# A change to a kernel

A Trainium2 kernel in raw Bass. Each change is traced through the code before it is run; then its result is given, and at the end why.

## The inputs

From the reference program:

~~~python
D_MODEL = 1024
BATCH = 1
SEQ = 512
DEPTH = 1
GLA_HEADS = 4
GLA_DK = D_MODEL // 2 // GLA_HEADS
GLA_DV = D_MODEL // GLA_HEADS
GLA_QK_W = GLA_HEADS * GLA_DK
GLA_V_W = GLA_HEADS * GLA_DV
GLA_GATE_RANK = 16
GLA_GATE_NORMALIZER = 16.0
GLA_LOG_GATE_MIN = -0.5
GLA_CHUNK = 64
SWA_HEADS = 8
SWA_KV_HEADS = 2
SWA_HEAD_DIM = 128
SWA_Q_W = SWA_HEADS * SWA_HEAD_DIM
SWA_KV_W = SWA_KV_HEADS * SWA_HEAD_DIM
SWA_WINDOW = 128
SWA_BLOCK = 128
ROPE_THETA = 10000.0
D_FF = -(-8 * D_MODEL // (3 * 256)) * 256
NORM_EPS = 1e-6
IN_SPLITS = (GLA_QK_W, GLA_QK_W, GLA_V_W, GLA_V_W, GLA_GATE_RANK, GLA_GATE_RANK,
             SWA_Q_W, SWA_KV_W, SWA_KV_W, D_MODEL, D_MODEL)
D_IN = sum(IN_SPLITS)
MEM_LEN = 256
DA_HEADS = 8
DA_HEAD_DIM = 64
DA_QK = DA_HEADS * 2 * DA_HEAD_DIM
DA_V = DA_HEADS * 2 * DA_HEAD_DIM
Q_BLOCK = 128
SSD_EXPAND = 2
SSD_INNER = SSD_EXPAND * D_MODEL
SSD_HEAD_DIM = 64
SSD_HEADS = SSD_INNER // SSD_HEAD_DIM
SSD_GROUPS = 4
SSD_STATE = 128
def setup_inputs(seed=0):
    out = dict(first_inputs(seed))
    for name, value in second_inputs(seed + 1).items():
        if name != "x":
            out[name + "_2"] = value
    return out
def setup_inputs(seed=0):
    import zlib
    import numpy as np
    out = dict(_drawn_inputs(seed))
    spreads = {}
    factors = {'gla_gate_bias_fwd': 8.0,
     'gla_gate_bias_bwd': 8.0,
     'gla_out_norm_g': 5.75,
     'swa_q_norm_g': 8.0,
     'swa_k_norm_g': 8.0,
     'swa_sinks': 8.0,
     'norm_ffn_g': 2.925,
     'ffn1_pre_g_2': 4.055,
     'ffn1_post_g_2': 5.74,
     'mix_pre_g_2': 2.84,
     'mix_post_g_2': 4.493,
     'b_gate_2': 8.0,
     'da_lambda_q1_2': 4.701,
     'da_lambda_k1_2': 8.0,
     'da_subln_g_2': 20.886,
     'ssd_conv_b_2': 4.117,
     'ssd_norm_g_2': 15.7,
     'xa_pre_g_2': 5.467,
     'xa_post_g_2': 25.931,
     'mem_norm_g_2': 3.531,
     'ffn2_pre_g_2': 40.06,
     'ffn2_post_g_2': 200.0,
     'ssd_D_2': 8.0}
    for name, (base, spread) in spreads.items():
        noise = np.random.default_rng([zlib.crc32(name.encode()), seed]).standard_normal(out[name].shape)
        drawn = base * np.exp(spread * noise) if base else spread * noise
        out[name] = __import__('jax').numpy.asarray(drawn.astype(out[name].dtype))
    for name, factor in factors.items():
        out[name] = (out[name] * factor).astype(out[name].dtype)
    return out
~~~

## The kernel

This version passes the check below. Parts that the changes do not touch are left out, as marked.

~~~python
from contextlib import ExitStack
import numpy as np
import concourse.bass as bass
from concourse import mybir
F32 = mybir.dt.float32
F32R = mybir.dt.float32r
ACT = mybir.ActivationFunctionType
ALU = mybir.AluOpType
AX = mybir.AxisListType.X
P = 128
S = 512
D = 1024
KC = D // P
EPS = 1e-6
SUBLN_EPS = 1e-5
EXP_LN_SET = "natural_log_exp_and_others"
# ... lines 17 to 22 left out
SSD_GROUPS, SSD_HEADS, SSD_P, SSD_STATE = 4, 32, 64, 128
# ... lines 24 to 27 left out
LINE = 32
def small_layout():
    cols, at = {}, 0
# ... lines 31 to 40 left out
        cols[name] = (at, n)
# ... lines 42 to 46 left out
def alloc(nc, ctx, c):
    def sb(name, shape, dt=F32):
        return ctx.enter_context(nc.sbuf_tensor(name, shape, dt))
    c.x = sb("x_res", [P, KC, S])
    c.h_hi = sb("h_hi", [P, KC, S], F32R)
    c.h_lo = sb("h_lo", [P, KC, S], F32R)
# ... lines 53 to 61 left out
    c.acc = [ctx.enter_context(nc.psum_tensor(f"acc{i}", [P, S], F32)) for i in range(2)]
    c.loaded = [ctx.enter_context(nc.semaphore(f"w_loaded{i}")) for i in range(2)]
    c.hi_done = ctx.enter_context(nc.semaphore("w_hi_done"))
    c.lo_done = ctx.enter_context(nc.semaphore("w_lo_done"))
# ... lines 66 to 71 left out
    at = SMALL[name][0] + k
# ... lines 73 to 80 left out
def stream_loads(c, sp, stream, following, after=None):
# ... lines 82 to 117 left out
def multiply_tile(c, pe, i, k0, t, parts, cols=slice(0, S), norm=None, between=None, keep=False):
    wait_bank_free(c, pe, i, t)
    first_chunk = 0
    for p, source in enumerate(parts):
        k = k0 + p
        chunks = c.stream.units[k % c.stream.n][0]
        pe.wait_ge(c.lo_done, c.unit + i * c.stream.n + k + 1)
        for j in range(chunks):
            if norm is not None:
                norm.ready(pe, first_chunk + j)
            mm = multiply_chunk(c, pe, k, t, j, source, cols, p == 0 and j == 0, p == len(parts) - 1 and j == chunks - 1)
            if j == chunks - 1 and not keep:
                mm.then_inc(c.used, 1)
            if between is not None:
                between(first_chunk + j)
        first_chunk += chunks
# ... lines 134 to 165 left out
    sb = lambda name, shape, dt=F32: ctx.enter_context(c.nc.sbuf_tensor(tag + name, shape, dt))
    ps = lambda name: ctx.enter_context(c.nc.psum_tensor(tag + name, [P, S], F32))
    sem = lambda name: ctx.enter_context(c.nc.semaphore(tag + name))
# ... lines 169 to 176 left out
    def __init__(self, c, ctx, gain, in_bank, places=None):
        sb, ps, sem = local(c, ctx)
# ... lines 179 to 183 left out
        self.places = places
        self.total, self.log_done, self.rstd_done, self.normed_done, self.hi_done = (
            sem("total"), sem("log_done"), sem("rstd_done"), sem("normed"), sem("h_hi"))
        self.lo_done = [sem("h_lo_even"), sem("h_lo_odd")]
# ... lines 188 to 226 left out
        sb, ps, sem = local(c, ctx)
        self.x, self.hi, self.lo, self.chunks = x, hi, lo, x.shape[1]
        self.hi_done, self.lo_done = sem("split_hi"), [sem("split_lo_even"), sem("split_lo_odd")]
# ... lines 230 to 243 left out
class MemoryNorm:
    def __init__(self, c, ctx, gain, source, hi, lo):
        sb, ps, sem = local(c, ctx)
        self.c, self.gain, self.source, self.hi, self.lo = c, gain, source, hi, lo
        self.mem, self.sq = sb("mem", [P, KC, MEM]), sb("mem_sq", [P, KC, MEM])
        self.rstd, self.mean = sb("mem_rstd", [P, MEM]), ps("mem_mean")
        self.loaded, self.steps, self.total, self.log_done, self.rstd_done, self.hi_done = (
            sem("mem_in"), sem("mem_steps"), sem("mem_total"), sem("mem_log"), sem("mem_rstd"), sem("mem_hi"))
    def on_sync(self, sp):
        sp.dma_start(self.mem[:], self.source).then_inc(self.loaded, 16)
    def on_gpsimd(self, pool):
        n = [0]
        def step(ins):
            n[0] += 1
            ins.then_inc(self.steps, 1)
            pool.wait_ge(self.steps, n[0])
# ... lines 260 to 282 left out
        sb, ps, sem = local(c, ctx)
# ... lines 284 to 286 left out
        self.hi_done, self.lo_done = sem("h_hi"), sem("h_lo")
# ... lines 288 to 302 left out
        at = t
# ... lines 304 to 320 left out
        self.done, self.first = done, first
# ... lines 322 to 334 left out
        sb, ps, sem = local(c, ctx)
# ... lines 336 to 457 left out
def post_norm_stage(c, y, gain, halved, store=None):
    nc = c.nc
    with ExitStack() as ctx:
        sb, ps, sem = local(c, ctx)
        rstd, part, sq = sb("rstd", [P, S]), sb("part", [P, 4, S]), sb("sq", [P, 2, S])
# ... lines 463 to 515 left out
def front_stage(c, ctx, inputs, gate_inputs, y_hi, y_lo):
    sb, ps, sem = local(c, ctx)
    x_in, small_in, ones_in, ident_in = inputs
    w_lr, up_in, keep_in, masks_in = gate_inputs
    H = GLA_HEADS
# ... lines 521 to 527 left out
    v_tok = sb("v_tok", [P, NT, 2 * P])
# ... lines 529 to 542 left out
        sem("low"), sem("lr"), sem("z"), sem("clamped"), sem("softplus"), sem("gate_scaled"), sem("cum"))
# ... lines 544 to 574 left out
    def _(pe):
        raw = [(y_hi, y_lo)]
        h = [(c.h_hi, c.h_lo)]
        def unit(i, u):
            multiply_tile(c, pe, 0, 6 * i + u, 6 * i + u, raw if i == 0 else h,
                          norm=Ready(h_lo_done, 0) if (i, u) == (1, 0) else None)
        def low():
# ... lines 582 to 698 left out
    def _(act):
# ... lines 700 to 747 left out
        def y_split(i):
# ... lines 749 to 829 left out
    def _(dve):
# ... lines 831 to 843 left out
        def norm(k):
# ... lines 845 to 886 left out
        def mask(i):
# ... lines 888 to 892 left out
        def make_states(i):
            dve.wait_ge(kv_done, i + 1)
            kv = lambda bank, half: b[bank][:, half * 2 * P:(half + 1) * 2 * P]
            steps = (((0, None, kv(2, 0)), (1, 1, kv(2, 1)), (2, 2, kv(3, 0))),
# ... lines 897 to 913 left out
        def y_split(i):
# ... lines 915 to 1009 left out
class Attention:
    def __init__(self, c, ctx, keys, maps, dv, scale, bias, turns=2, places=None):
        sb, ps, sem = local(c, ctx)
        self.c, self.keys, self.maps, self.dv, self.scale, self.bias = c, keys, maps, dv, scale, bias
        self.width = max(n for _, n in keys) * P
        self.at = []
        at = 0
# ... lines 1017 to 1022 left out
            places = ([[sb(f"s{par}_{m}", [P, at * P]) for m in range(maps)] for par in range(2)], sb("pt", [P, at, P]))
        self.s, self.pt = places
# ... lines 1025 to 1042 left out
    def score_tile(self, pe, g, j, parts):
        n, m = divmod(j, self.maps)
        first, count = self.keys[n]
# ... lines 1046 to 1091 left out
    def outputs(self, pe, g, v_tok):
        pe.wait_ge(self.pt_done, self.turns + (g + 1) * NT)
        pe.wait_ge(self.y_free, (g + 1) * self.dv)
        for e in range(self.dv):
            for n in range(NT):
                first, count = self.keys[n]
# ... lines 1098 to 1103 left out
        sb, ps, sem = local(c, ctx)
# ... lines 1105 to 1135 left out
def swa_stage(c, ctx, y_hi, y_lo, tables, y_gla, part):
    sb, ps, sem = local(c, ctx)
    bias, cos, sin, rot = sb("bias", [P, 3 * P]), sb("cos", [P, S]), sb("sin", [P, S]), sb("rot", [P, P])
    keys = swa_keys()
# ... lines 1140 to 1144 left out
    v, v_tok, sink_exp = sb("v", [P, S]), sb("v_tok", [P, NT, P]), sb("sink_exp", [P, 2, NT])
# ... lines 1146 to 1150 left out
    v_turned, v_done, sink_done, hi_done, chain, sinks_in = (
# ... lines 1152 to 1345 left out
def gated_stage(c, ctx, branches, per, prior, out_hi, out_lo, out, gate_bias=None, whole=None):
    sb, ps, sem = local(c, ctx)
    sig, total, term = sb("sig", [P, S]), sb("total", [P, 2, S]), sb("term", [P, S])
    sum_done, hi_done, lo_done, chain = sem("sum"), sem("hi"), sem("lo"), sem("vector_chain")
# ... lines 1350 to 1352 left out
    split = Split(c, ctx, *whole) if whole is not None else None
# ... lines 1354 to 1374 left out
    def _(act):
# ... lines 1376 to 1378 left out
        def body(i, last):
            for t, b, u, a in tiles():
# ... lines 1381 to 1388 left out
                if b == nb - 1 and out_hi is not None:
                    act.wait_ge(sum_done, per * i + t + 1)
                    act.activation(out_hi[:, bass.ds(per * i + t, 1), :], total[:, t % 2, :],
                                   ACT.Copy).then_inc(hi_done, 1)
        rounds_of(c, act, body)
    @block.vector
    def _(dve):
        if split is not None:
            split.on_vector(dve)
        def body(i, last):
            n = [0]
            for t, b, u, a in tiles():
# ... lines 1401 to 1406 left out
                if b == 0 and before is None:
                    dve.tensor_tensor(whole, sig[:], c.acc[1][:], ALU.mult).then_inc(c.acc_free[1], 1)
                    final = None
                else:
                    dve.tensor_tensor(term[:], sig[:], c.acc[1][:], ALU.mult).then_inc(c.acc_free[1], 1)
# ... lines 1412 to 1416 left out
                if b == nb - 1:
# ... lines 1418 to 1421 left out
                    if out_hi is not None:
                        at = bass.ds(per * i + t, 1)
                        dve.wait_ge(hi_done, per * i + t + 1)
                        dve.tensor_tensor(out_lo[:, at, :], total[:, t % 2, :], out_hi[:, at, :].bitcast(F32),
                                          ALU.subtract).then_inc(lo_done, 1)
                        dve.wait_ge(lo_done, per * i + t + 1)
        rounds_of(c, dve, body)
LAM_INIT = 0.2
GH = SSD_HEADS // SSD_GROUPS
SUM, MINUS_SUM, DT, TO_END, WHOLE = range(5)
class SsdSteps:
    def __init__(self, c, ctx, tok, scratch, w_dt, keep_in, last_in, banks, places):
        H = SSD_HEADS
        sb, ps, sem = local(c, ctx)
        self.c, self.tok, self.scratch, self.sources = c, tok, scratch, (w_dt, keep_in[0:H, :], last_in)
# ... lines 1437 to 1442 left out
        self.tables_in, self.hi_done, self.lo_done, self.projected = (
            sem("tables"), sem("hi"), sem("lo"), sem("projected"))
# ... lines 1445 to 1452 left out
    def store(self, sp):
        sp.wait_ge(self.dve_done, 9)
        sp.dma_start(self.scratch.rearrange("g j h s -> (g j h) s"), self.sums[:]).then_inc(self.stored, 16)
    def project(self, pe, between):
        pe.wait_ge(self.lo_done, 1)
# ... lines 1458 to 1465 left out
    def turn(self, pe):
        H = SSD_HEADS
# ... lines 1468 to 1472 left out
    def last_rows(self, pe):
        H = SSD_HEADS
        pe.wait_ge(self.tok_done, 1)
        pe.matmul(self.whole[:, 0:NT * H], self.last[:], self.by_tok[:], start=True, stop=True).then_inc(self.whole_done, 1)
    def split_weights(self, act):
        act.wait_ge(self.tables_in, 48)
        act.activation(self.hi[:], self.raw[:], ACT.Copy).then_inc(self.hi_done, 1)
# ... lines 1480 to 1490 left out
    def tables(self, act):
        tok, H = self.tok, SSD_HEADS
        act.preload_act_table_set(EXP_LN_SET)
        act.wait_ge(self.turn_done, 2)
        act.activation(self.by_tok[:], self.turned[0][:, 0:NT * H], ACT.Copy).then_inc(self.tok_done, 1)
        act.wait_ge(self.tok_done, 1)
        act.activation(tok[:, :, SUM], self.grouped(self.by_tok[:]), ACT.Copy).then_inc(self.tok_done, 1)
        act.activation(tok[:, :, MINUS_SUM], self.grouped(self.by_tok[:]), ACT.Copy, scale=-1.0).then_inc(self.tok_done, 1)
        act.activation(tok[:, :, DT], self.grouped(self.turned[1][:, 0:NT * H]), ACT.Copy).then_inc(self.tok_done, 1)
        act.wait_ge(self.whole_done, 1)
        act.activation(tok[:, :, WHOLE], self.grouped(self.whole[:, 0:NT * H]), ACT.Exp).then_inc(self.tok_done, 1)
        act.wait_ge(self.dve_done, 10)
        act.activation(tok[:, :, TO_END], tok[:, :, TO_END], ACT.Exp).then_inc(self.tok_done, 1)
# ... lines 1504 to 1507 left out
    def split_weights_lo(self, dve):
        dve.wait_ge(self.hi_done, 1)
        dve.tensor_tensor(self.lo[:], self.raw[:], self.hi[:].bitcast(F32), ALU.subtract).then_inc(self.lo_done, 1)
# ... lines 1511 to 1514 left out
    def steps(self, dve):
        e, u, v = self.e, self.u, self.v
        dve.wait_ge(self.act_done, 3)
        self._step(dve, dve.tensor_scalar(u, e, 1.0, None, ALU.add))
        dve.wait_ge(self.act_done, 4)
        self._step(dve, dve.scalar_tensor_tensor(e, u, -1.0, e, ALU.mult, ALU.add))
        self._step(dve, dve.reciprocal(u, u))
        self._step(dve, dve.scalar_tensor_tensor(e, e, 1.0, u, ALU.add, ALU.mult))
        self._step(dve, dve.tensor_tensor(v, v, e, ALU.add))
        self._step(dve, dve.scalar_tensor_tensor(self.dt[:], self.x, 0.0, v, ALU.max, ALU.add))
        self._step(dve, dve.tensor_scalar(u, self.dt[:], self.a_neg[:], -1.0, ALU.mult, ALU.mult))
        self._step(dve, dve.tensor_tensor_scan(self.sums[:], self.keep[:], u, 0.0, ALU.mult, ALU.add))
# ... lines 1527 to 1539 left out
def branch_stage(c, ctx, places, y_hi, y_lo, causal, gain, part, steps):
    sb, ps, sem = local(c, ctx)
    H = DA_HEADS
    mask = sb("mask", [P, S])
# ... lines 1544 to 1546 left out
    v_tok = sb("v_tok", [P, 2, NT, P])
# ... lines 1548 to 1553 left out
    v_turned, squared, total, rstd_done, y_done, hi_done, lo_done, chain, scaled, v_done = (
        sem("v_turned"), sem("squared"), sem("total"), sem("rstd"), sem("y"), sem("y_hi"), sem("y_lo"),
        sem("vector_chain"), sem("scaled"), sem("v_tok"))
    norm = Norm(c, ctx, gain, True, [att.s[1][m][:, n * S:(n + 1) * S] for m in range(2) for n in range(2)])
    steps = SsdSteps(c, ctx, *steps, (*att.score, *att.turn),
# ... lines 1559 to 1564 left out
    def _(sp):
        sp.dma_start(mask[:], causal).then_inc(tables_in, 16)
        steps.load(sp)
        n = c.stream.n
        for k in range(n):
# ... lines 1570 to 1573 left out
            sp.wait_ge(c.lo_done, c.unit + k + 1)
            load_unit(c, sp, k % 2, chunks, src(0))
        sp.wait_ge(steps.stored, 16)
# ... lines 1577 to 1647 left out
    def _(act):
        def take(g, name, to):
            k = places[name, g]
            wait_tile(c, act, 0, k)
            act.activation(to[:, g % 2, :], c.acc[k % 2][:], ACT.Copy).then_inc(c.acc_free[k % 2], 1)
        def take_v_tok(g):
            act.wait_ge(v_turned, g + 1)
            act.activation(v_tok[:, g % 2], mixed[:], ACT.Copy).then_inc(mixed_free, 1)
# ... lines 1656 to 1665 left out
        def y_split(g):
            act.wait_ge(y_done, g + 1)
            act.activation(y_hi[:, g, :], y[:], ACT.Copy).then_inc(hi_done, 1)
        def weights_hi(g, name):
            split_hi(c, act, 0, places[name, g])
        def gate(g):
# ... lines 1672 to 1675 left out
            act.activation(part[:, g, :], c.acc[k % 2][:], ACT.Sigmoid, bias=bias).then_inc(c.acc_free[k % 2], 1)
# ... lines 1677 to 1714 left out
    def _(dve):
# ... lines 1716 to 1724 left out
        dve.tensor_tensor(lam[:, 7:8], lam[:, 5:6], lam[:, 6:7], ALU.subtract).then_inc(lam_done, 1)
        dve.wait_ge(lam_done, 2)
        dve.wait_ge(tables_in, 16)
        def weights(g):
# ... lines 1729 to 1739 left out
            for n in range(NT):
                at = slice(att.at[n] * P, (att.at[n] + n + 1) * P)
                s1, s2 = (att.s[par][m][:, at] for m in range(2))
# ... lines 1743 to 1745 left out
        def normed_output(g):
            dve.wait_ge(rstd_done, g + 1)
            if g > 0:
                dve.wait_ge(lo_done, g)
# ... lines 1750 to 1753 left out
        def y_split(g):
            dve.wait_ge(hi_done, g + 1)
            dve.tensor_tensor(y_lo[:, g, :], y[:], y_hi[:, g, :].bitcast(F32), ALU.subtract).then_inc(lo_done, 1)
        def weights_lo(g, name):
            split_lo(c, dve, 0, places[name, g])
        def product(j):
# ... lines 1760 to 1762 left out
            dve.tensor_tensor(part[:, j, :], part[:, j, :], c.acc[k % 2][:], ALU.mult).then_inc(c.acc_free[k % 2], 1)
            weights_lo(j, "value")
        for g in range(H):
# ... lines 1766 to 1775 left out
            if g > 0:
                y_split(g - 1)
            if g == 4:
                steps.split_weights_lo(dve)
            weights_lo(g, "gate")
        steps.argument(dve)
        normed_output(H - 1)
        y_split(H - 1)
        for j in range(2):
            product(j)
        steps.steps(dve)
        for j in range(2, 5):
            product(j)
        steps.to_end(dve)
        for j in range(5, KC):
            product(j)
def scan_units(a):
    order = [(n, g) for g in range(SSD_GROUPS) for n in ("b", "c", *(f"{n}{j}" for j in range(GH // 2) for n in "xz"))]
    index = {"b": 0, "c": 1, **{f"x{j}": 2 + j for j in range(4)}, **{f"z{j}": 6 + j for j in range(4)}}
# ... lines 1795 to 1812 stand in the diff
    b_turned, b_tok_done, cb_raw, cb_done = sem("b_turned"), sem("b_tok"), sem("cb_raw"), sem("cb")
    turned, x_dt, x_end, state_raw, states = sem("x_turned"), sem("x_dt"), sem("x_end"), sem("state_raw"), sem("states")
    cut_done, decayed, pair_decayed, weighed = sem("cut"), sem("decay"), sem("pair_decay"), sem("m")
    off_done, diag_done, moved_done, skip_done, joined, y_done = (
        sem("off"), sem("diag"), sem("moved"), sem("skip"), sem("joined"), sem("y"))
    squared, total, log_done, rstd_done, y_out_done = sem("squared"), sem("total"), sem("log"), sem("rstd"), sem("y_out")
    block = ctx.enter_context(c.nc.Block())
    at = lambda t: slice(t * P, (t + 1) * P)
# ... lines 1821 to 1823 left out
    rate = lambda i, j, kind, n: tok[:, i, kind, 0:n, 2 * j:2 * j + 2].unsqueeze(3).to_broadcast([P, n, 2, SSD_P])
    @block.sync
    def _(sp):
        def load_rows(p):
            s, (i, j) = p % 2, divmod(p, GP)
            sp.dma_start(rows[:, s], scratch[i, j].unsqueeze(0).to_broadcast([P, 2, S])).then_inc(rows_in[s], 16)
            for h in range(2):
                sp.dma_start(pair_rows[64 * h:64 * h + 64, s, :],
                             scratch[i, j, h].unsqueeze(0).to_broadcast([64, S])).then_inc(rows_in[s], 16)
        behind = {places[f"x{j + 1}", i] if j + 1 < GP else places["b", i + 1]: GP * i + j
                  for i in range(G) for j in range(GP) if GP * i + j + 2 < GP * G}
        sp.dma_start(mask[:], c.fwd_mask).then_inc(mask_in, 16)
# ... lines 1836 to 1838 left out
        for k in range(n):
            ahead, unit = (c.stream, k + 2) if k + 2 < n else (c.following, k + 2 - n)
            chunks, src = ahead.units[unit]
            sp.wait_ge(c.lo_done, c.unit + k + 1)
# ... lines 1843 to 1847 left out
    def _(pe):
# ... lines 1849 to 1899 left out
        def between(behind):
            def steps(chunk):
                for step, n in behind.get(chunk, ()):
                    step(n)
            return steps
# ... lines 1905 to 1928 left out
    def _(act):
        def take(name, i):
            n, k = CONV.index(name), places[name, i]
# ... lines 1932 to 1938 stand in the diff
        def silu(name, i):
            n = CONV.index(name)
            act.wait_ge(convolved, 6 * i + n + 1)
# ... lines 1942 to 1948 left out
            act.activation(to, conv[:, n % 2, :], ACT.Silu).then_inc(silued, 1)
        def z_silu(j, i):
# ... lines 1951 to 1954 left out
            act.activation(zs[:, j % 2, :], c.acc[k % 2][:], ACT.Silu).then_inc(c.acc_free[k % 2], 1)
# ... lines 1956 to 1958 left out
        def decays(p):
# ... lines 1960 to 1963 left out
            for h in range(2):
                for t in range(NT):
                    ins = act.activation(decay[:, h, at(t)], rows[:, p % 2, h, at(t)], ACT.Exp,
                                         bias=tok[:, i, MINUS_SUM, t, 2 * j + h:2 * j + h + 1])
# ... lines 1968 to 1971 left out
        def square(p):
# ... lines 1973 to 1975 left out
            act.activation(sq[:], y_out[:, p, :], ACT.Square).then_inc(squared, 1)
# ... lines 1977 to 1983 left out
        def gate(g):
# ... lines 1985 to 1987 left out
            act.activation(gates[:, g, :], c.acc[k % 2][:], ACT.Sigmoid, bias=bias).then_inc(c.acc_free[k % 2], 1)
        act.wait_ge(padded, 1)
        for i in range(G):
# ... lines 1991 to 1996 left out
            act.activation(b_tok[:], pb[:], ACT.Copy).then_inc(b_tok_done, 1)
            if i > 0:
                square(GP * i - 1)
            for j in range(GP):
# ... lines 2001 to 2004 left out
                act.preload_act_table_set(EXP_LN_SET)
# ... lines 2006 to 2014 left out
        gate(2)
        act.preload_act_table_set(EXP_LN_SET)
        root(G - 1)
# ... lines 2018 to 2023 stand in the diff
        def convolve(name, i):
            n = CONV.index(name)
            dve.wait_ge(taken, 6 * i + n + 1)
            wait_evacuated(c, dve, 0, places[name, i])
            for k in (2, 1, 0):
                ins = dve.scalar_tensor_tensor(conv[:, n % 2, :], u[:, n % 2, k:k + S], small("ssd_conv_w_2", 24 * i + 6 * k + n),
                                               conv[:, n % 2, :], ALU.mult, ALU.add)
                if k:
                    n_[0] += 1
                    ins.then_inc(chain, 1)
                    dve.wait_ge(chain, n_[0])
                else:
                    ins.then_inc(convolved, 1)
        def low(name, i):
            split_lo(c, dve, 0, places[name, i])
        def mask_cb(i):
            dve.wait_ge(cb_raw, i + 1)
            dve.tensor_tensor(cb[:], pb[:].rearrange("p (t l) -> p t l", t=NT),
                              mask[:].unsqueeze(1).to_broadcast([P, NT, P]), ALU.mult).then_inc(cb_done, 1)
        def cut(p):
            i, j = divmod(p, GP)
            dve.wait_ge(rows_in[p % 2], 48 * (p // 2 + 1))
            for h in range(2):
                by_chunk = rows[:, p % 2, h].rearrange("p (t l) -> p t l", t=NT)
                ins = dve.tensor_tensor(by_chunk, by_chunk, tok[:, i, SUM, :, 2 * j + h:2 * j + h + 1].to_broadcast([P, NT, P]), ALU.min)
# ... lines 2049 to 2068 left out
        def make_states(p):
# ... lines 2070 to 2074 left out
            for t in (1, 2):
                dve.wait_ge(states, 5 * p + (1 if t == 1 else 3))
                for h in range(2):
                    cols, r = slice(SSD_P * h, SSD_P * (h + 1)), 2 * j + h
                    dve.scalar_tensor_tensor(state[:, t, cols], state[:, t - 1, cols], tok[:, i, WHOLE, t, r:r + 1],
                                             pst[:, t * P + SSD_P * h:t * P + SSD_P * (h + 1)],
                                             ALU.mult, ALU.add).then_inc(states, 1)
        def finish(p):
# ... lines 2083 to 2090 left out
            dve.scalar_tensor_tensor(y_out[:, p, :], xs[:, j % 2, :], small("ssd_D_2", p), pd[:],
                                     ALU.mult, ALU.add).then_inc(skip_done, 1)
        def normed_output(i):
            dve.wait_ge(rstd_done, i + 1)
            dve.wait_ge(squared, GP * (i + 1))
            for p in range(GP * i, GP * (i + 1)):
                dve.scalar_tensor_tensor(y_out[:, p, :], y_out[:, p, :], small("ssd_norm_g_2", p), rstd[:],
# ... lines 2098 to 2101 left out
        for i in range(G):
            p = GP * i
            low("b", i)
            convolve("b", i)
            if i > 0:
                finish(p - 1)
# ... lines 2108 to 2115 stand in the diff
                low(f"z{j}", i)
                if j == 0:
                    mask_cb(i)
                scale_x(p + j)
# ... lines 2120 to 2123 left out
        low("gate", 0)
        finish(GP * G - 1)
        low("gate", 1)
        low("gate", 2)
        low("gate", 3)
# ... lines 2129 to 2134 stand in the diff
            pool.wait_ge(moved_done, p + 1)
            pool.wait_ge(skip_done, p + 1)
            pool.tensor_tensor(y_out[:, p, P:], y_out[:, p, P:], moved[:, P:], ALU.add).then_inc(joined, 1)
            pool.wait_ge(joined, p + 1)
# ... lines 2139 to 2156 stand in the diff
    def _(sp):
        memory.on_sync(sp)
        stream_loads(c, sp, c.stream, c.following)
# ... lines 2160 to 2178 stand in the diff
        lows(dve, 0)
        for g in range(KC):
            split_lo(c, dve, 0, 2 * g)
            wait_tile(c, dve, 0, 2 * g + 1)
            dve.tensor_tensor(gates[:, g, :], gates[:, g, :], c.acc[g % 2][:], ALU.mult).then_inc(c.acc_free[g % 2], 1)
            wait_evacuated(c, dve, 0, g)
            dve.tensor_tensor(part[:, g, :], part[:, g, :], gates[:, g, :], ALU.add).then_inc(sum_done, 1)
            split_lo(c, dve, 0, 2 * g + 1)
    @block.gpsimd
# ... lines 2188 to 2197 stand in the diff
    heads = range(1, XA_HEADS)
    order = ([("k", 0, e) for e in range(2)] + [("mo", t) for t in range(KC)] + [("v", 0, e) for e in range(2)]
             + [(n, g, e) for g in heads for n in "kv" for e in range(2)]
             + [("q", g, e) for g in range(XA_HEADS) for e in range(2)]
             + [("xo", t) for t in range(4)] + [("xo", t, n) for n in range(2) for t in range(4, KC)])
    def source(name, n, *rest):
        if name in ("mo", "xo"):
            return a["w_mix_out_2" if name == "mo" else "w_xo"][n]
        return a["w_xa"][n // 2, 6 * (n % 2) + 2 * "kvq".index(name) + rest[0]]
    return [(KC, lambda i, u=u: source(*u)) for u in order], {u: k for k, u in enumerate(order)}
def last_down_units(a, name, parts):
    order = list(range(6)) + [6, 7, 6, 7]
    return [(e - b, lambda i, t=t, b=b, e=e: a[name][t, :, b * P:e * P]) for t in order for b, e in parts]
class Squares:
    def __init__(self, c, ctx, total, firsts, cols, slots):
        sb, ps, sem = local(c, ctx)
        self.c, self.total, self.firsts, self.slots, self.cols = c, total, firsts, slots, cols
        self.sq = sb("sq", [P, 2 * S])
        self.squared, self.summed = sem("squared"), sem("summed")
    def place(self, n):
        w = self.cols[n].stop - self.cols[n].start
        at = n % self.slots[n]
        return self.sq[:, at * w:(at + 1) * w]
    def square(self, act, n, x):
        if n in self.firsts:
            act.wait_ge(self.summed, n)
            act.activation(self.total[:, self.cols[n]], x, ACT.Square).then_inc(self.summed, 1)
# ... lines 2225 to 2227 left out
    def gather(self, eng, n):
        if n in self.firsts:
            return
        eng.wait_ge(self.squared, n + 1 - sum(f <= n for f in self.firsts))
        eng.wait_ge(self.summed, n)
        at = self.total[:, self.cols[n]]
        eng.tensor_tensor(at, at, self.place(n), ALU.add).then_inc(self.summed, 1)
def tail_stage(c, streams, places, parts, at, mem_h, y, gains, out):
    s_cross, s_up, s_down = streams
# ... lines 2237 to 2245 left out
    with ExitStack() as ctx:
        sb, ps, sem = local(c, ctx)
# ... lines 2248 to 2251 left out
        heads_hi, heads_lo, keys, v_tok, v, q, s0, s1, pt = at
# ... lines 2253 to 2261 left out
        v_turned, v_done, hi_done, chain = sem("v_turned"), sem("v_tok"), sem("y_hi"), sem("vector_chain")
        mean_y, log_y, rooted_y, mean_x, log_x, rooted_x = (
            sem("mean_y"), sem("log_y"), sem("root_y"), sem("mean_x"), sem("log_x"), sem("root_x"))
        t_done, x_done, h_hi_done, h_lo_done = sem("t"), [sem("x_even"), sem("x_odd")], sem("h_hi"), sem("h_lo")
# ... lines 2266 to 2280 left out
        def part(dve, n, j):
# ... lines 2282 to 2286 left out
            cols = norm_cols[n]
# ... lines 2288 to 2290 left out
        def add(eng, n, j):
            eng.wait_ge(t_done, KC * n + j + 1)
            at = c.x[:, j, norm_cols[n]]
            eng.tensor_tensor(at, at, t_place(n, j), ALU.add).then_inc(x_done[j % 2], 1)
# ... lines 2295 to 2299 left out
        def take_lo(dve, n, j):
            dve.wait_ge(h_hi_done, KC * n + j + 1)
            dve.wait_ge(x_done[j % 2], x_count(n, j))
            gain, cols = xa_pre if n == 0 else ffn_pre, norm_cols[n]
            dve.scalar_tensor_tensor(c.h_lo[:, j, cols], c.x[:, j, cols], vec(c, gain, j),
                                     c.h_hi[:, j, cols].bitcast(F32), ALU.mult, ALU.subtract).then_inc(h_lo_done, 1)
# ... lines 2306 to 2311 left out
        def root_of_y(act, n):
# ... lines 2313 to 2315 left out
            cols = norm_cols[n]
            act.activation(root_y[:, cols], banks[n], ACT.Ln, scale=1.0 / D, bias=c.eps[:, 0:1]).then_inc(log_y, 1)
# ... lines 2318 to 2340 left out
        def _(pe):
            mem, h = [(mem_hi, mem_lo)], [(c.h_hi, c.h_lo)]
# ... lines 2343 to 2351 left out
            def memory(n, g, e, behind={}):
# ... lines 2353 to 2399 left out
            def xo_chunks(n, chunks):
                k = XO0 + n
                if chunks[0] == 0:
                    wait_bank_free(c, pe, 0, k)
                    pe.wait_ge(c.lo_done, c.unit + k + 1)
# ... lines 2405 to 2433 left out
            for n, m in ((1, 0), (0, 1), (1, 1)):
                for j in range(KC):
                    if n == 1 and m == 0 and j == 0:
                        wait_bank_free(c, pe, 0, 1)
                        pe.wait_ge(c.lo_done, c.unit + 2)
# ... lines 2439 to 2444 left out
            with pe.Fori(1, FFC) as i:
                multiply_tile(c, pe, i, 0, 0, h)
                multiply_tile(c, pe, i, 1, 1, h)
            enter(down_phase)
            per = len(parts)
            for n in range(6):
                multiply_tile(c, pe, 0, n * per, n, sources, norm=None if n else Ready(hid_lo_done, 0))
            for m in range(2):
                for n in range(2):
                    k = 6 + 2 * m + n
                    multiply_tile(c, pe, 0, k * per, k, sources, HALVES[m],
# ... lines 2456 to 2458 left out
        def _(act):
            def take(u):
# ... lines 2461 to 2463 left out
                to = keys[:, g, e, :] if n == "k" else v[:, g % 2, e, :]
                if n == "v" and g >= 2:
                    act.wait_ge(v_turned, g - 1)
                act.activation(to, c.acc[k % 2][:, 0:MEM], ACT.Copy).then_inc(c.acc_free[k % 2], 1)
            def take_v_tok(g):
                act.wait_ge(v_turned, g + 1)
                act.activation(v_tok[:, g], v_bank[:], ACT.Copy).then_inc(v_done, 1)
            def take_heads(g):
                for e in range(2):
                    act.wait_ge(att.outs, 2 + 2 * g + e + 1)
                    act.activation(heads_hi[:, 2 * g + e, :], att.out[e][:], ACT.Copy).then_inc(hi_done, 1)
            def split_merged(n):
                act.activation(heads_hi[:, n, :], y[:, n, :], ACT.Copy).then_inc(merged_hi, 1)
            def weights(u):
                split_hi(c, act, 0, places[u])
            def steps(n, first, end):
# ... lines 2480 to 2485 stand in the diff
                split_merged(n)
            take(("k", 0, 0))
            weights(("k", 0, 0))
# ... lines 2489 to 2498 left out
            order = [("v", 0, 0), ("v", 0, 1)] + [(n, g, e) for g in range(1, XA_HEADS) for n in "kv" for e in range(2)]
            for m, u in enumerate(order):
                take(u)
# ... lines 2502 to 2512 stand in the diff
                    take_heads(g - 2)
                if g > 0:
                    att.exponentials(act, g - 1, (g - 1) % 2)
# ... lines 2516 to 2528 left out
            for n in range(12):
# ... lines 2530 to 2534 left out
                if n > 8:
                    steps(1, 2 * n - 18, 2 * n - 16)
            steps(1, 6, KC)
            root_of_y(act, 2)
            steps(2, 0, KC)
# ... lines 2540 to 2547 left out
            def hid_high(i):
                act.wait_ge(hid_done, i + 1)
                act.activation(hid_hi[:, bass.ds(i, 1), :], hid[:], ACT.Copy).then_inc(hid_hi_done, 1)
# ... lines 2551 to 2569 left out
        def _(dve):
            def merged_low(n):
                dve.wait_ge(merged_hi, n + 1)
                dve.tensor_tensor(heads_lo[:, n, :], y[:, n, :], heads_hi[:, n, :].bitcast(F32),
                                  ALU.subtract).then_inc(merged_lo[n % 2], 1)
            def weights(u):
                split_lo(c, dve, 0, places[u])
            def take_q(g, e):
# ... lines 2578 to 2581 left out
                dve.tensor_tensor(q[:, g % 2, e, :], c.acc[k % 2][:], root_x[:], ALU.mult).then_inc(c.acc_free[k % 2], 1)
# ... lines 2583 to 2589 left out
            def heads_low(g):
                for e in range(2):
                    dve.wait_ge(hi_done, 2 * g + e + 1)
                    dve.tensor_tensor(heads_lo[:, 2 * g + e, :], att.out[e][:], heads_hi[:, 2 * g + e, :].bitcast(F32),
                                      ALU.subtract).then_inc(att.y_free, 1)
            def take_y(k, row, cols):
                wait_tile(c, dve, 0, k)
                dve.tensor_copy(y[:, row, cols], c.acc[k % 2][:, cols]).then_inc(c.acc_free[k % 2], 1)
            def steps(n, first, end):
                for j in range(first, end):
                    if j < KC:
                        part(dve, n, j)
                    if n > 0 and j % 2 == 0 and 0 < j <= KC:
# ... lines 2603 to 2608 stand in the diff
            dve.wait_ge(zeroed, 1)
            for n in (0, 2):
                merged_low(n)
            weights(("k", 0, 0))
# ... lines 2613 to 2616 left out
                take_y(places["mo", n], n, full)
                if n == KC - 1:
                    y_sq.gather(dve, n)
                weights(("mo", n))
# ... lines 2621 to 2628 stand in the diff
                if g > 0:
                    att.maxima(dve, g - 1, (g - 1) % 2)
                take_q(g, 0)
                weights(("q", g, 0))
# ... lines 2633 to 2641 left out
            for n in range(12):
# ... lines 2643 to 2650 left out
                if n >= 8:
                    steps(1, 2 * n - 16, 2 * n - 14)
            steps(1, 8, KC + 2)
            steps(2, 0, KC + 2)
# ... lines 2655 to 2658 left out
            def hid_low(i):
                dve.wait_ge(hid_hi_done, i + 1)
                dve.tensor_tensor(hid_lo[:, bass.ds(i, 1), :], hid[:], hid_hi[:, bass.ds(i, 1), :].bitcast(F32),
                                  ALU.subtract).then_inc(hid_lo_done, 1)
                dve.wait_ge(hid_lo_done, i + 1)
            wait_tile(c, dve, 0, 0)
            dve.tensor_copy(gate[:], c.acc[0][:]).then_inc(c.acc_free[0], 1)
            split_lo(c, dve, 0, 0)
            wait_tile(c, dve, 0, 1)
            dve.tensor_copy(up[:], c.acc[1][:]).then_inc(c.acc_free[1], 1)
# ... lines 2669 to 2677 left out
            with dve.Fori(1, FFC) as i:
                wait_tile(c, dve, i, 0)
                dve.tensor_tensor(gate[:], c.acc[0][:], root_x[:], ALU.mult).then_inc(gate_done, 1)
# ... lines 2681 to 2684 left out
                dve.tensor_tensor(up[:], c.acc[1][:], root_x[:], ALU.mult).then_inc(c.acc_free[1], 1)
# ... lines 2686 to 2691 left out
            for n in range(10):
# ... lines 2693 to 2697 left out
                row, cols = n if n < 8 else n - 2, y_cols[20 + n]
                dve.tensor_copy(y[:, row, cols], c.acc[n % 2][:, cols]).then_inc(c.acc_free[n % 2], 1)
# ... lines 2700 to 2706 left out
        def _(pool):
            for n in range(1, KC, 2):
                pool.wait_ge(merged_hi, n + 1)
                pool.tensor_tensor(heads_lo[:, n, :], y[:, n, :], heads_hi[:, n, :].bitcast(F32),
                                   ALU.subtract).then_inc(merged_lo[n % 2], 1)
# ... lines 2712 to 2749 left out
def build_program(nc, a, out):
# ... lines 2751 to 2770 left out
    units, scan_places = scan_units(a)
    s_ssd = Stream(1, units, len(units))
    s_sout = Stream(1, [(KC, lambda i, g=g, u=u: a["w_ssd_out"][g, u]) for g in range(KC) for u in (1, 2)], KC)
    units, cross_places = cross_units(a)
    s_cross = Stream(1, units, len(units))
# ... lines 2776 to 2778 left out
    def pair(ctx, name, chunks, cols=S):
        return (ctx.enter_context(nc.sbuf_tensor(name + "_hi", [P, chunks, cols], F32R)),
                ctx.enter_context(nc.sbuf_tensor(name + "_lo", [P, chunks, cols], F32R)))
    def buf(ctx, name, shape):
        return ctx.enter_context(nc.sbuf_tensor(name, shape, F32))
    def placed(name, shape, dt):
        return nc.alloc_sbuf_tensor_at(name, shape, dt, offset=PLACES[name])
    scratch = nc.dram_tensor("ssd_sums", (SSD_GROUPS, GH // 2, 2, S), F32).ap()
    c.fwd_mask = a["masks"][:, 0]
    with ExitStack() as ctx:
        alloc(nc, ctx, c)
        with ExitStack() as mix:
# ... lines 2791 to 2793 left out
            y_swa, part = pair(mix, "y_swa", KC), buf(mix, "part_gla", [P, KC, S])
            swa_stage(c, s_swa, s_mix, *y_swa, [a[n] for n in ("swa_bias", "cos", "sin", "rot")], y_gla, part)
            merged = pair(mix, "merged", KC)
            gated_stage(c, s_mix, s_out, [[y_swa]], 1, part, *merged, None)
# ... lines 2798 to 2804 left out
        part = buf(part_place, "part_attn", [P, KC, S])
        with ExitStack() as mix:
            tok = buf(mix, "tok", [P, SSD_GROUPS, 5, NT, GH])
            with ExitStack() as g:
                y_da = pair(g, "y_da", KC)
                branch_stage(c, s_da, s_ssd, branch_places, *y_da, a["causal"], "mix_pre_g_2", part,
# ... lines 2811 to 2819 stand in the diff
                ("v_tok", [P, XA_HEADS, 2, 2 * P], F32), ("v", [P, 2, 2, MEM], F32), ("q", [P, 2, 2, S], F32),
                ("s0", [P, NT * 2 * P], F32), ("s1", [P, NT * 2 * P], F32), ("pt", [P, NT * 2, P], F32))]
            tail_stage(c, (s_cross, s_gu3, s_dn3), cross_places, DOWN, at, mem_h, part,
                       ("mix_post_g_2", "xa_pre_g_2", "xa_post_g_2", "ffn2_pre_g_2", "ffn2_post_g_2"), out)
# ... lines 2824 to 2832 left out
    at, out = 0, []
# ... lines 2834 to 2838 left out
def padded(ws, first, cols=P):
    w = np.zeros((ws[0].shape[0], cols), np.float32)
    for x, f in zip(ws, first):
# ... lines 2842 to 2875 left out
        at, n = SMALL[name]
# ... lines 2877 to 2918 left out
~~~

## The check

Each version is built for the chip and then run in the instruction-level simulator with its race detector on. The run must end, and the outputs must be finite and agree with the reference within bounds. A version can fail by a data race, a semaphore race, a deadlock, NaN or inf, wrong values, a read of memory that it has not written, or a refusal by the build. The simulator fills memory that was never written with NaN and refuses most reads of bytes that still belong to an earlier tile.

## Change 1, to the kernel above

~~~diff
--- before.py
+++ after.py
@@ -1795,18 +1795,26 @@
     units = [(KC, lambda i, n=n, g=g: a["w_ssd"][g, index[n]]) for n, g in order]
     units += [(KC, lambda i, g=g: a["w_ssd_out"][g, 0]) for g in range(KC)]
     return units, {u: k for k, u in enumerate(order + [("gate", g) for g in range(KC)])}
+EARLY = 6
+HID = 110976
+EARLY_AT = 209408
+PLACES = {"y_ssd_lo": HID + 2560, "y_ssd_early": EARLY_AT, "heads_hi": HID, "heads_lo": HID + 16384, "keys": HID + 32768, "v_tok": HID + 40960, "v": HID + 49152,
+          "q": HID + 53248, "s0": HID + 61440, "s1": HID + 65536, "mem_h_hi": HID + 69632, "mem_h_lo": HID + 77824,
+          "pt": HID + 86016}
 @stage
-def scan_stage(c, ctx, places, tok, scratch, y_out, gates):
+def scan_stage(c, ctx, places, tok, scratch, y_out, gates, y_split):
     sb, ps, sem = local(c, ctx)
     GP, G = GH // 2, SSD_GROUPS
-    u, conv = sb("conv_in", [P, 2, 3 + S]), sb("conv", [P, 2, S])
+    u, conv = sb("conv_in", [P, 2, LINE + S]), sb("conv", [P, 2, S])
     xs, zs = sb("xs", [P, 2, S]), sb("z_silu", [P, 2, S])
     b_, c_, b_tok = sb("b", [P, S]), sb("c", [P, S]), sb("b_tok", [P, NT, P])
     cb, decay, m = sb("cb", [P, NT, P]), sb("decay", [P, 2, S]), sb("m", [P, 2, S])
     xdt, xend, state = sb("x_dt", [P, NT, P]), sb("x_to_end", [P, 3, P]), sb("state", [P, 3, P])
     moved, pair_decay, sq, rstd = sb("moved", [P, S]), sb("pair_decay", [P, S]), sb("sq", [P, S]), sb("rstd", [P, S])
+    mask = sb("mask", [P, P])
     rows, pair_rows = sb("rows", [P, 2, 2, S]), sb("pair_rows", [P, 2, S])
-    mask = sb("mask", [P, P])
+    y_low, early = y_split
+    early_hi, early_lo = sem("early_hi"), sem("early_lo")
     px, pst, pb, pn, pd, po = (ps(n) for n in ("px", "pst", "pb", "pn", "pd", "po"))
     mask_in, padded, rows_in = sem("mask_in"), sem("padded"), [sem("rows0"), sem("rows1")]
     taken, convolved, chain, silued, z_done = sem("taken"), sem("conv"), sem("chain"), sem("silu"), sem("z_silu")
@@ -1932,7 +1940,7 @@
             wait_tile(c, act, 0, k)
             if 6 * i + n >= 2:
                 act.wait_ge(convolved, 6 * i + n - 1)
-            act.activation(u[:, n % 2, 3:], c.acc[k % 2][:], ACT.Copy).then_inc(taken, 1)
+            act.activation(u[:, n % 2, 3:3 + S], c.acc[k % 2][:], ACT.Copy).then_inc(taken, 1)
             act.activation(conv[:, n % 2, :], c.acc[k % 2][:], ACT.Identity, scale=small("ssd_conv_w_2", 24 * i + 18 + n),
                            bias=small("ssd_conv_b_2", 6 * i + n)).then_inc(c.acc_free[k % 2], 1)
             split_hi(c, act, 0, k)
@@ -2018,6 +2026,10 @@
         act.preload_act_table(ACT.Sigmoid)
         for g in range(3, KC):
             gate(g)
+            if g < KC - 1:
+                for p in (2 * g - 6, 2 * g - 5):
+                    if p < EARLY:
+                        act.activation(early[:, p, :], y_out[:, p, :], ACT.Copy).then_inc(early_hi, 1)
     @block.vector
     def _(dve):
         n_ = [0]
@@ -2108,8 +2120,8 @@
             low("c", i)
             convolve("c", i)
             for j in range(GP):
+                convolve(f"x{j}", i)
                 low(f"x{j}", i)
-                convolve(f"x{j}", i)
                 cut(p + j)
                 if j > 0:
                     finish(p + j - 1)
@@ -2129,6 +2141,11 @@
         normed_output(G - 1)
         for g in range(4, KC):
             low("gate", g)
+            for p in (2 * g - 8, 2 * g - 7):
+                if p < EARLY:
+                    dve.wait_ge(early_hi, p + 1)
+                    dve.tensor_tensor(y_low[:, p, :], y_out[:, p, :], early[:, p, :].bitcast(F32),
+                                      ALU.subtract).then_inc(early_lo, 1)
     @block.gpsimd
     def _(pool):
         for p in range(GP * G):
@@ -2139,18 +2156,25 @@
             pool.wait_ge(z_done, p + 1)
             pool.tensor_tensor(y_out[:, p, :], y_out[:, p, :], zs[:, p % 2, :], ALU.mult).then_inc(y_done, 1)
 @stage
-def values_stage(c, ctx, y, y_low, gates, part, memory):
-    high, low = [c.h_hi, c.h_lo], [y_low[:, n * KC:(n + 1) * KC, :] for n in range(2)]
+def values_stage(c, ctx, y, split, gates, part, memory):
+    y_low, early = split
+    low = [y_low[:, n * KC:(n + 1) * KC, :] for n in range(2)]
+    high = [c.h_hi, c.h_lo]
     memory = MemoryNorm(c, ctx, *memory)
     sb, ps, sem = local(c, ctx)
     hi_done, lo_done, sum_done = sem("y_hi"), [sem("y_lo_even"), sem("y_lo_odd")], sem("sum")
     block = ctx.enter_context(c.nc.Block())
     class Halves:
         def ready(self, pe, k):
-            pe.wait_ge(lo_done[k % 2], k // 2 + 1)
+            if k >= EARLY:
+                pe.wait_ge(lo_done[k % 2], (k - EARLY) // 2 + 1)
+    class FirstHigh:
+        def __getitem__(self, at):
+            rows, j, cols = at
+            return (early if j < EARLY else c.h_hi)[rows, j, cols]
     def lows(eng, first):
-        for k in range(first, 2 * KC, 2):
-            eng.wait_ge(hi_done, k + 1)
+        for k in range(EARLY + first, 2 * KC, 2):
+            eng.wait_ge(hi_done, k - EARLY + 1)
             eng.tensor_tensor(low[k // KC][:, k % KC, :], y[:, k, :], high[k // KC][:, k % KC, :].bitcast(F32),
                               ALU.subtract).then_inc(lo_done[k % 2], 1)
     @block.sync
@@ -2160,19 +2184,19 @@
     @block.tensor
     def _(pe):
         for g in range(KC):
-            multiply_tile(c, pe, 0, 2 * g, g, list(zip(high, low)), norm=Halves() if g == 0 else None)
-            if g == 4:
+            multiply_tile(c, pe, 0, 2 * g, g, list(zip([FirstHigh(), c.h_lo], low)), norm=Halves() if g == 0 else None)
+            if g == 2:
                 memory.on_tensor(pe)
     @block.scalar
     def _(act):
-        act.preload_act_table_set(EXP_LN_SET)
-        for k in range(2 * KC):
+        for k in range(EARLY, 2 * KC):
             act.activation(high[k // KC][:, k % KC, :], y[:, k, :], ACT.Copy).then_inc(hi_done, 1)
         for k in range(2 * KC):
             split_hi(c, act, 0, k)
-            if k == 10:
+            if k == 6:
+                act.preload_act_table_set(EXP_LN_SET)
                 memory.roots(act)
-            if k == 14:
+            if k == 11:
                 memory.take_hi(act)
     @block.vector
     def _(dve):
@@ -2188,10 +2212,6 @@
     def _(pool):
         lows(pool, 1)
         memory.on_gpsimd(pool)
-HID = 110976
-PLACES = {"y_ssd_lo": HID + 2560, "heads_hi": HID, "heads_lo": HID + 16384, "keys": HID + 32768, "v_tok": HID + 40960, "v": HID + 49152,
-          "q": HID + 53248, "s0": HID + 61440, "s1": HID + 65536, "mem_h_hi": HID + 69632, "mem_h_lo": HID + 77824,
-          "pt": HID + 86016}
 HALF = S // 2
 HALVES = [slice(n * HALF, (n + 1) * HALF) for n in range(2)]
 def cross_units(a):
@@ -2480,6 +2500,7 @@
                 for j in range(first, end):
                     take_hi(act, n, j)
                     square_x(act, n, j)
+            HIGH = [2, 3] + [5 + 2 * j for j in range(KC - 3)]
             enter(cross)
             act.preload_act_table_set(EXP_LN_SET)
             for n in range(4):
@@ -2502,11 +2523,12 @@
                 weights(u)
                 if m == 0:
                     root_of_y(act, 0)
-                if 2 <= m < 2 + KC:
-                    steps(0, m - 2, m - 1)
+                if m in HIGH:
+                    steps(0, HIGH.index(m), HIGH.index(m) + 1)
                 if u[0] == "k" and u[2] == 0:
                     take_v_tok(u[1] - 1)
             take_v_tok(XA_HEADS - 1)
+            steps(0, KC - 1, KC)
             root_of_x(act, 0)
             for g in range(XA_HEADS):
                 if g > 1:
@@ -2603,6 +2625,11 @@
                         add(dve, n, j - 1)
                     if n < 3 and j >= 2:
                         take_lo(dve, n, j - 2)
+            BESIDE = {1: [(part, 0)], 2: [(part, 1)]}
+            for j in range(KC - 2):
+                BESIDE[3 + 2 * j] = [(take_lo, j)]
+                BESIDE[4 + 2 * j] = [(part, j + 2)]
+            BESIDE[13] += [BESIDE.pop(14)[0]]
             enter(cross)
             att.start_dve(dve)
             dve.memset(zero[:], 0.0).then_inc(zeroed, 1)
@@ -2621,8 +2648,10 @@
             order = [("v", 0, 0), ("v", 0, 1)] + [(n, g, e) for g in range(1, XA_HEADS) for n in "kv" for e in range(2)]
             for m, u in enumerate(order):
                 weights(u)
-                if 1 <= m < 1 + KC + 2:
-                    steps(0, m - 1, m)
+                for step, j in BESIDE.get(m, ()):
+                    step(dve, 0, j)
+            for j in (KC - 2, KC - 1):
+                take_lo(dve, 0, j)
             for g in range(XA_HEADS):
                 if g > 1:
                     heads_low(g - 2)
@@ -2811,9 +2840,10 @@
                              (tok, scratch, a["w_dt"], a["keep"], a["last"]))
             with ExitStack() as ssd:
                 y_ssd, gates = buf(ssd, "y_ssd", [P, 2 * KC, S]), buf(ssd, "gates", [P, KC, S])
-                scan_stage(c, s_ssd, s_sout, scan_places, tok, scratch, y_ssd, gates)
+                y_split = (placed("y_ssd_lo", [P, 2 * KC, S], F32R), placed("y_ssd_early", [P, EARLY, S], F32R))
+                scan_stage(c, s_ssd, s_sout, scan_places, tok, scratch, y_ssd, gates, y_split)
                 mem_h = [placed(n, [P, KC, MEM], F32R) for n in ("mem_h_hi", "mem_h_lo")]
-                values_stage(c, s_sout, s_cross, y_ssd, placed("y_ssd_lo", [P, 2 * KC, S], F32R), gates, part, ("mem_norm_g_2", a["mem"], *mem_h))
+                values_stage(c, s_sout, s_cross, y_ssd, y_split, gates, part, ("mem_norm_g_2", a["mem"], *mem_h))
         with part_place:
             at = [placed(n, shape, dt) for n, shape, dt in (
                 ("heads_hi", [P, KC, S], F32R), ("heads_lo", [P, KC, S], F32R), ("keys", [P, XA_HEADS, 2, MEM], F32),
~~~

### Trace

1. Hunks, in order.
   - `HID` and `PLACES` move up, `EARLY` and `EARLY_AT` are new, and `y_ssd_early` is added at 209408.
   - `scan_stage` gains `y_split`; `conv_in` becomes `[P, 2, LINE + S]`; `mask` moves ahead of `rows`; semaphores `early_hi` and `early_lo` are new.
   - `take` writes `3:3 + S`.
   - ACT copies `y_out` rows 0 to 5 into `early`; DVE subtracts them into `y_low`.
   - `convolve(x)` now precedes `low(x)`.
   - `values_stage` starts its splits at row 6, uses `FirstHigh`, and moves the memory steps earlier.
   - `tail_stage` spreads the n = 0 steps by `HIGH` and `BESIDE`.
   - `build_program` places both tensors before the scan.

2. Addresses. `tok` is 4*5*4*8*4 = 2560 bytes. `y_ssd_lo` sits at HID + 2560 = 113536 and is 32768 bytes. With `part` and the resident tensors below, it can miss the live `y_ssd` neither above nor below, so the old split was in place: `low[k]` over `y[k]`. That puts `y_ssd` at 113536 to 146304 and `gates` up to 162688.

3. Scan buffers from 162688:
   - `conv_in` 2*544*4 = 4352
   - `conv`, `xs`, `zs` 12288
   - `b`, `c`, `b_tok` 6144
   - `cb`, `decay`, `m` 10240
   - `xdt`, `xend`, `state` 5120
   - `moved`, `pair_decay`, `sq`, `rstd` 8192
   - `mask` 512

   The sum is 46848, so `rows` starts at 209536 and `pair_rows` ends at 221824. The old end was about 221600, so growth is about 224 bytes. The exact limit is not printed, but the passing stack already went this high by this reckoning.

4. `early` is 6*2048 = 12288 bytes, 209408 to 221696. By this sum it covers the last 128 bytes of `mask`, all of `rows`, and all but the tail of `pair_rows`. Does any of them still have a reader when ACT writes `early`? The first write follows `gate(3)`. `mask` is last read by `mask_cb(3)`, `rows` by `cut(15)` and the decays of pair 15. Those precede `finish(15)` on DVE, which precedes `low("gate", 1)`, and ACT has passed `root(G - 1)`, which needs the squares of the last group. No row DMA is due after pair 15. The 128-byte offset lands on dead bytes.

5. Is `y_out` final when ACT reads rows 0 to 5? They belong to groups 0 and 1. Only `normed_output(G - 1)`, rows 12 to 15, is printed after the loop, so the earlier groups were normalised inside it. ACT's later gate tiles depend on DVE weight splits issued after those. The Trainium skill (PSUM page) describes the VectorE and ScalarE queues as strict FIFO.

6. Counts. ACT g = 3 does p 0, 1; g = 4 does 2, 3; g = 5 does 4, 5; g = 6 gives 6, 7, skipped. DVE g = 4 waits `early_hi` 1, 2; g = 5 waits 3, 4; g = 6 waits 5, 6; g = 7 gives nothing. Cycle? DVE at g = 4 has issued `low("gate", 4)` and waits for copies after `gate(3)`, which needs only earlier splits. DVE at g = 6 waits for copies after `gate(5)`; `low("gate", 5)` and `low("gate", 6)` precede that wait. No cycle. The in-place subtraction follows `early_hi` of its own row, so it overwrites `y_out` only after ACT has read it.

7. `early_lo` is never waited on. Who orders these writes before PE's reads in the next stage? They cross a `Block` boundary, as `gates` already does from ACT to DVE. The barrier code is not printed; the cross-stage use rests on it.

8. The x swap. `convolve` waits on `taken` and on evacuation. In `take`, both ACT evacuations come before `split_hi`, so neither depends on `low` of the same tile. `chain` counts through `n_[0]` in issue order and stays consistent. The reads `k:k + S` for k = 2, 1, 0 lie within columns 0 to 513; columns 0 to 2 are the pad, and `take` fills 3 to 514.

9. Values. ACT raises `hi_done` for k = 6 to 15, ten times. DVE handles 6, 8, ..., 14 and Pool 7, 9, ..., 15, each waiting for k - 5. `ready(6)` wants even 1, `ready(7)` odd 1, `ready(15)` odd 5; five increments exist on each. `FirstHigh` returns `early` for j < 6 and `c.h_hi` for 6 and 7; the second part uses `c.h_lo` for rows 8 to 15. Every row has a writer under the right name. The body of `multiply_chunk` is left out, but the three-index form matches the `[P, KC, S]` tensors. ACT and DVE write the F32R tensors as before.

10. Does `early` collide with the memory norm? `mem`, `mem_sq` and `mem_rstd` take 17408 bytes from 162688 to 180096; `mem_h` covers 180608 to 196992. Both lie below 209408. `placed` already overlapped a live buffer without trouble; in the tail it does so at HID too.

11. Memory steps. PE runs `memory.on_tensor` after tile 2, which needs weight units 0 to 5. ACT waits in `roots` after `split_hi(6)`, when those were long supplied. The needed squares come from Pool, after `lows`, whose `hi_done` increments ACT issued first. `take_hi` at 11 follows `roots`. The EXP/LN preload moves to just before `roots`; only copies run ahead of it, and the Trainium skill (ScalarE page) lists copy among the functions in every set.

12. Tail. `order` has 2 + 12 = 14 entries, m 0 to 13. DVE: part 0 and 1 at m 1 and 2; `take_lo` j at 3 + 2j; part j + 2 at 4 + 2j; key 14 (part 7) is folded into 13; `take_lo` 6 and 7 follow. All eight of each occur once. ACT: j = 0, 1 at m 2, 3, then j = 2 to 6 at 5, 7, 9, 11, 13, and j = 7 after.

13. Dependencies: ACT j = 2 at m 5 needs part 2 at DVE m 4; j = 6 at 13 needs part 6 at 12; j = 7 needs part 7 at DVE 13, placed before `take_lo` 6. DVE `take_lo` 5 at 13 needs ACT j = 5 at 11. The split of each m precedes its step on both engines. DVE adds are guarded by `n > 0`, so dropping `steps` for n = 0 loses none. Slot reuse of `t` is no tighter, since part j + 2 now follows `take_lo` j.

14. ACT's eighth square now follows its last K/V take and `take_v_tok(XA_HEADS - 1)`. If PE waited for the x mean inside the K/V tiles, there would be a cycle. PE's lines there are left out. `root_of_x(0)` already stood after the loop, so nothing printed demands the earlier place.

15. Weighing: no printed line gives a fault. The riskiest new access is ACT's write of `early` over `rows` and `pair_rows`, closed by its place after `root(G - 1)` and `gate(3)`. Remaining risks are the unseen PE position of the x mean, which would be a deadlock, and the unseen space limit. The forecast is that the version passes.

Verdict before the run: it passes the check (chance of passing: 80 in 100).

### Result

The version passed the check.

## Why change 1 passed

A near version deadlocked:

~~~text
DeadlockException: Deadlock detected!
simulate(): machine quiescent with 17 timeline(s) still parked — deadlock:
  Core 0: PE waits for PL, PL waits for ACT, ACT waits for PE.
  The program has branches, so an instruction said to be still to come may never run.
  Core 0: PE is stuck at I-14305 (Matmult, kernel.py:2343): 19_summed (Sem176) is 7 and must be >= 8. PL I-17236 (TensorTensor, kernel.py:2254) would add 1, but comes 1 instruction after I-17235, where PL is stuck; 16 more instructions would add to it.
[cut]
~~~

From that version to this one:

~~~diff
--- before.py
+++ after.py
@@ -1806,5 +1806,5 @@
     sb, ps, sem = local(c, ctx)
     GP, G = GH // 2, SSD_GROUPS
-    u, conv = sb("conv_in", [P, 2, 3 + S]), sb("conv", [P, 2, S])
+    u, conv = sb("conv_in", [P, 2, LINE + S]), sb("conv", [P, 2, S])
     xs, zs = sb("xs", [P, 2, S]), sb("z_silu", [P, 2, S])
     b_, c_, b_tok = sb("b", [P, S]), sb("c", [P, S]), sb("b_tok", [P, NT, P])
@@ -1941,5 +1941,5 @@
             if 6 * i + n >= 2:
                 act.wait_ge(convolved, 6 * i + n - 1)
-            act.activation(u[:, n % 2, 3:], c.acc[k % 2][:], ACT.Copy).then_inc(taken, 1)
+            act.activation(u[:, n % 2, 3:3 + S], c.acc[k % 2][:], ACT.Copy).then_inc(taken, 1)
             act.activation(conv[:, n % 2, :], c.acc[k % 2][:], ACT.Identity, scale=small("ssd_conv_w_2", 24 * i + 18 + n),
                            bias=small("ssd_conv_b_2", 6 * i + n)).then_inc(c.acc_free[k % 2], 1)
@@ -2501,5 +2501,5 @@
                     take_hi(act, n, j)
                     square_x(act, n, j)
-            HIGH = [2, 3] + [4 + 2 * j for j in range(1, KC - 2)]
+            HIGH = [2, 3] + [5 + 2 * j for j in range(KC - 3)]
             enter(cross)
             act.preload_act_table_set(EXP_LN_SET)
~~~

The place that could most easily break is the ACT list that says after which K/V unit each x chunk is taken and squared. `order` has 2 + 3·4 = 14 entries, so `m` runs 0 to 13. `HIGH = [2, 3] + [5 + 2 * j for j in range(KC - 3)]` gives 2, 3, 5, 7, 9, 11, 13: chunks 0 to 6 all run, and `steps(0, KC - 1, KC)` adds chunk 7.

The near version's list is 2, 3, 6, 8, 10, 12, 14. `m` never equals 14, so `if m in HIGH` drops chunk 6 silently. ACT then makes seven squares, one straight into `total` and six through `squared`. `gather` for n = 7 needs `squared` at 7 and finds 6.

The message fits: PE needs `19_summed` 8 and it is 7; Pool is stuck one instruction before its add, waiting for ACT; ACT waits for PE, likely in `root_of_x(0)` for the mean. The deciding rule comes from the code: every chunk index must be a value the loop reaches, or be run after it. The two `conv_in` hunks do not touch this chain; their effect alone is not run.

The trace in hindsight. The forecast was right. Steps 12 and 13 decided it: 14 entries, ACT at m 2, 3, 5, 7, 9, 11, 13, chunk 7 afterwards. The pass settles step 14's doubt about the mean and, for this schedule, the space doubt of steps 3 and 15. The Trainium skill (SBUF page) gives 224 KiB active per partition, 229376 bytes, of which about 208 KiB are usable beside the DMA scratch; `y_ssd_early` ends at offset 221696, inside the active size, and the build accepted it. Where the scratch lies is not printed, and the pass, a run in the simulator, is no proof for the chip. Step 2 infers the base of `y_ssd`; steps 5, 7 and 14, the unprinted readers in step 4, and the slot claim in step 13 rest on left-out lines.

To carry over. When per-chunk work is spread over a loop by a list of trip numbers, list those numbers against the loop's last trip and check that every chunk runs exactly once, because a number past the end drops its chunk without an error.
